# A change to a kernel

A Trainium2 kernel in raw Bass. Each change is traced through the code before it is run; then its result is given, and at the end why.

## The inputs

From the reference program:

~~~python
D_MODEL = 1024
BATCH = 1
SEQ = 1024
DEPTH = 2
DEC_BATCH = 1
DEC_SEQ = 32
PAST_LEN = 2048
CHUNK = 64
A_HEADS = 4
A_HEAD_DIM = 64
A_WIDTH = A_HEADS * A_HEAD_DIM
A_CHUNK = 128
B_HEADS = 8
B_KV_HEADS = 2
HEAD_DIM = 64
B_WIDTH = B_HEADS * HEAD_DIM
B_KV_WIDTH = B_KV_HEADS * HEAD_DIM
IDX_HEADS = 4
IDX_DIM = 64
TOPK_MAX = 256
Q_BLOCK = 128
ROPE_THETA = 10000.0
C_GROUPS = 4
C_WIDTH = 256
CONV_WIDTH = 31
MIX_WIDTH = A_WIDTH + B_WIDTH + C_WIDTH
D_FF = -(-(8 * D_MODEL) // (3 * 256)) * 256
N_MOD = 6
EPS = 1e-6
IN_SIZES = (2 * A_WIDTH, B_WIDTH, B_KV_WIDTH, B_KV_WIDTH, IDX_HEADS * IDX_DIM, IDX_DIM, IDX_HEADS, 2 * C_WIDTH)
N_IN = 2 * A_WIDTH + B_WIDTH + 2 * B_KV_WIDTH + IDX_HEADS * IDX_DIM + IDX_DIM + IDX_HEADS + 2 * C_WIDTH
kernel_name = 'hybrid_streaming_encoder_step'
_drawn_inputs = setup_inputs
def setup_inputs(seed: int = 0) -> dict:
    key = jax.random.key(seed)
    kk = jax.random.split(key, 26)
    nrm = lambda k, shape, s: jax.random.normal(k, shape, jnp.float32) * s
    return {
        'x_prompt': nrm(kk[0], (BATCH, SEQ, D_MODEL), 1.0),
        'x_sample': nrm(kk[1], (DEC_BATCH, DEC_SEQ, D_MODEL), 1.0),
        'cache_k': nrm(kk[2], (DEPTH, DEC_BATCH, PAST_LEN, B_KV_HEADS, HEAD_DIM), 1.0),
        'cache_v': nrm(kk[3], (DEPTH, DEC_BATCH, PAST_LEN, B_KV_HEADS, HEAD_DIM), 1.0),
        'cache_kidx': nrm(kk[4], (DEPTH, DEC_BATCH, PAST_LEN, IDX_DIM), 1.0),
        'state_conv': nrm(kk[5], (DEPTH, DEC_BATCH, CONV_WIDTH - 1, C_WIDTH), 0.5),
        'c_prompt': nrm(kk[6], (BATCH, D_MODEL), 1.0),
        'c_sample': nrm(kk[7], (DEC_BATCH, D_MODEL), 1.0),
        'w_ada': nrm(kk[8], (DEPTH, D_MODEL, N_MOD * D_MODEL), 0.5 * D_MODEL ** -0.5),
        'b_ada': nrm(kk[9], (DEPTH, N_MOD * D_MODEL), 0.01),
        'g_norm1': 1.0 + nrm(kk[10], (DEPTH, D_MODEL), 0.01),
        'g_norm2': 1.0 + nrm(kk[11], (DEPTH, D_MODEL), 0.01),
        'w_in': nrm(kk[12], (DEPTH, D_MODEL, N_IN), D_MODEL ** -0.5),
        'w_spatial': nrm(kk[13], (DEPTH, A_HEADS, A_CHUNK, A_CHUNK), A_CHUNK ** -0.5),
        'b_spatial': 1.0 + nrm(kk[14], (DEPTH, A_HEADS, A_CHUNK), 0.1),
        'w_dw': nrm(kk[15], (DEPTH, CONV_WIDTH, C_WIDTH), CONV_WIDTH ** -0.5),
        'b_dw': nrm(kk[16], (DEPTH, C_WIDTH), 0.01),
        'g_cnorm': 1.0 + nrm(kk[17], (DEPTH, C_WIDTH), 0.01),
        'w_out': nrm(kk[18], (DEPTH, MIX_WIDTH, D_MODEL), MIX_WIDTH ** -0.5),
        'w_gate': nrm(kk[19], (DEPTH, D_MODEL, D_FF), D_MODEL ** -0.5),
        'w_up': nrm(kk[20], (DEPTH, D_MODEL, D_FF), D_MODEL ** -0.5),
        'w_down': nrm(kk[21], (DEPTH, D_FF, D_MODEL), D_FF ** -0.5),
        'g_final': 1.0 + nrm(kk[22], (D_MODEL,), 0.01),
    }
def setup_inputs(seed=0):
    import zlib
    import numpy as np
    out = dict(_drawn_inputs(seed))
    spreads = {}
    factors = {'b_ada': 3.325,
     'g_norm1': 4.915,
     'g_norm2': 8.0,
     'b_spatial': 3.802,
     'b_dw': 8.0,
     'g_cnorm': 8.0,
     'g_final': 5.646}
    for name, (base, spread) in spreads.items():
        noise = np.random.default_rng([zlib.crc32(name.encode()), seed]).standard_normal(out[name].shape)
        drawn = base * np.exp(spread * noise) if base else spread * noise
        out[name] = __import__('jax').numpy.asarray(drawn.astype(out[name].dtype))
    for name, factor in factors.items():
        out[name] = (out[name] * factor).astype(out[name].dtype)
    return out
~~~

## The kernel

This version passes the check below. Parts that the changes do not touch are left out, as marked.

~~~python
from contextlib import ExitStack
import numpy as np
import concourse.bass as bass
from concourse import mybir
ALU = mybir.AluOpType
ACT = mybir.ActivationFunctionType
AX = mybir.AxisListType
F32 = mybir.dt.float32
F32R = mybir.dt.float32r
BF16 = mybir.dt.bfloat16
U32 = mybir.dt.uint32
P = 128
D = 1024
KD = D // P
SEQ, DEC, PAST = 1024, 32, 2048
TOK = SEQ + DEC
# ... lines 17 to 19 left out
QB = SEQ // P
# ... lines 21 to 32 left out
SEARCHED = list(range(2, QB))
WIDTHS = [(i + 1) * P for i in SEARCHED] + [SAMPLE_KEYS]
# ... lines 35 to 46 left out
L_UNITS = [(i, b, c, min(512, (i + 1) * P - c)) for i in range(QB) for b in range(4) for c in range(0, (i + 1) * P, 512)]
S_UNITS = [(i, kb) for i in range(QB) for kb in range(i + 1)]
N_L, N_S = len(L_UNITS), len(S_UNITS)
ORDER = [u for i in range(-1, QB) for u in
# ... lines 51 to 74 left out
assert sum(SEARCH_AFTER.values()) == BITS
assert sum(SEARCH_IN.values()) + sum(len(at) for at in SEARCH_BEHIND.values()) == BITS
# ... lines 77 to 85 left out
TILE = TOK * 4
# ... lines 87 to 93 left out
class Signal:
    def __init__(self, sem, per_layer, first=0):
        self.sem, self.per_layer, self.first = sem, per_layer, first
    def at(self, l, n):
        assert not isinstance(n, int) or isinstance(l, int) or n + self.first > 0
        return l * self.per_layer + (n + self.first)
def build(nc, a, o):
    a, o = dict(a), dict(o)
    with ExitStack() as ctx:
        def signal(name, per_layer, first=0):
            return Signal(ctx.enter_context(nc.semaphore(name)), per_layer, first)
        base = nc.sbuf_base + (-nc.sbuf_base) % 64
        end = nc.sbuf_usable_end
        def place(name, off, shape, dt):
            size = int(np.prod(shape[1:])) * (2 if dt == BF16 else 4)
            assert base + off + size <= end, (name, base + off + size - end)
            return nc.alloc_sbuf_tensor_at(name, shape, dt, offset=base + off)
        X_O = 0
        H_O = X_O + KD * TILE
        RING_O = H_O + 2 * KD * (TILE + 8)
        R_O = RING_O + 5 * 4096
        x = place("x", X_O, [P, KD, TOK], F32)
        h_hi = place("h_hi", H_O, [P, KD, TOK], F32R)
        h_lo = place("h_lo", H_O + KD * TILE, [P, KD, TOK], F32R)
        u_hi = place("u_hi", H_O, [P, KD, TOK + 2], F32R)
        u_lo = place("u_lo", H_O + KD * (TILE + 8), [P, KD, TOK + 2], F32R)
        mix = place("mix", H_O, [P, KD, TOK], F32)
        W_O = H_O + KD * TILE
# ... lines 122 to 127 stand in the diff
        cy = place("cy", X_O + 4 * TILE, [P, 2, TOK], F32)
        sg = place("sg", X_O + 4 * TILE + 2 * HPW * 4, [P, TOK], F32)
        wsp = place("wsp", X_O + 5 * TILE + 2 * HPW * 4, [P, 4, P], F32)
        assert X_O + 5 * TILE + 2 * HPW * 4 + 2048 <= H_O
        w_raw = place("w_raw", RING_O, [P, KD, P], F32)
        w_hi = [place(f"w_hi{s}", RING_O + 4096 * (1 + s), [P, KD, P], F32R) for s in range(2)]
# ... lines 134 to 139 stand in the diff
        CW_O = R_O + 2 * HPW * 4
        cw = [place(f"cw{s}", CW_O + s * 4096, [P, 8, P], F32) for s in range(CONV_SLOTS)]
        kic = place("kic", CW_O + 8192, [P, PAST], F32)
        assert CW_O + CONV_SLOTS * 4096 <= R_O + 6 * TILE
        qi = place("qi", R_O + 6 * TILE, [P, 2, TOK], F32)
        ki = place("ki", R_O + 8 * TILE, [P, TOK], F32)
        notsel = place("notsel", R_O + 6 * TILE, [P, SC_AT[-1]], BF16)
        SC_O = R_O + 9 * TILE
        score = place("score", SC_O, [P, SC_AT[-1]], F32)
        kcache = place("kcache", SC_O, [P, PAST], F32)
        vcache = place("vcache", SC_O + PAST * 4, [P, PAST // P, 2, P], F32)
        Z_O = SC_O + SC_AT[-1] * 4
        ada_row = [place(f"ada_row{s}", Z_O + s * 2048, [2, 4 * P], F32) for s in range(2)]
        swapped = place("swapped", Z_O, [P, TOK], F32)
        wiT = place("wiT", Z_O + ZB, [P, TOK], F32)
        co = place("co", Z_O + ZB, [P, SEQ // CB + 1, CB], F32)
        st_tmp = place("st_tmp", Z_O + ZB, [P, TOK], F32)
        rank = place("rank", Z_O, [P, SEQ], F32)
        rank_samp = place("rank_samp", SC_O, [P, SAMPLE_KEYS], F32)
        CS_O = Z_O + 2 * ZB
        cossin = place("cossin", CS_O, [P, 2, TOK], F32)
        negmax = place("negmax", CS_O, [P, 8, P], F32R)
        recip = place("recip", CS_O + 4096, [64, 2, 512], F32)
        ada_later = [place(f"ada_later{s}", X_O + s * 4096, [P, D], F32) for s in range(ADA_SLOTS)]
        ada_junk = place("ada_junk", X_O + ADA_SLOTS * 4096, [P, D], F32)
# ... lines 165 to 167 left out
        sq = [place(f"sq{s}", H_O + (KD + 5 + s) * TILE, [P, TOK], F32) for s in range(2)]
        sumsq = place("sumsq", H_O + (KD + 7) * TILE, [P, TOK], F32)
        sq2 = [place("sq2_0", Z_O + ZB, [P, TOK], F32), place("sq2_1", CS_O, [P, TOK], F32)]
        sumsq2 = place("sumsq2", CS_O + TILE, [P, TOK], F32)
        hf = [place(f"hf{s}", R_O + (4 + s) * TILE, [P, TOK], F32) for s in range(4)]
        m_hi = place("m_hi", R_O, [P, KD, TOK], F32R)
        m_lo = place("m_lo", R_O + KD * TILE, [P, KD, TOK], F32R)
        a_hi = place("a_hi", R_O, [P, GROUPS[0], TOK], F32R)
        a_lo = place("a_lo", R_O + GROUPS[0] * TILE, [P, GROUPS[0], TOK], F32R)
        gate_f = place("gate_f", R_O + 2 * GROUPS[0] * TILE, [P, TOK], F32)
        act_f = place("act_f", R_O + (2 * GROUPS[0] + 1) * TILE, [P, TOK], F32)
        at = [CS_O + 2 * TILE]
# ... lines 180 to 188 left out
        ones_r = small("ones_r", [P, P], F32R)
        neg_ident = small("neg_ident", [P, 4, P], BF16)
# ... lines 191 to 195 left out
        wi = small("wi", [P, QB + 1, 4], F32)
# ... lines 197 to 219 left out
        ps = ctx.enter_context(nc.psum_tensor("ps", [P, 8, 512], F32))
# ... lines 221 to 233 left out
        DMA = 16
# ... lines 235 to 238 left out
        vec_loaded = signal("vec_loaded", DMA)
        rot_loaded = signal("rot_loaded", DMA)
        wsp_loaded = signal("wsp_loaded", DMA)
# ... lines 242 to 252 left out
        ada_loaded = [signal(f"ada_loaded{s}", 24 * DMA) for s in range(2)]
# ... lines 254 to 265 left out
        w_loaded = signal("w_loaded", STRIPS * DMA)
# ... lines 267 to 276 left out
        kv_rot = signal("kv_rot", 5)
        ki_twice = signal("ki_twice", DMA)
        ki_stored = signal("ki_stored", DMA)
        kv_stored = signal("kv_stored", 2 * DMA)
# ... lines 281 to 283 left out
        kic_loaded = signal("kic_loaded", 2 * DMA)
# ... lines 285 to 289 left out
        x_saved = signal("x_saved", DMA, -DMA)
        x_back = [signal(f"x_back{s}", 4 * DMA) for s in range(2)]
        hp_edges = signal("hp_edges", 1)
        state_loaded = signal("state_loaded", 2 * DMA)
        hp_ready = signal("hp_ready", 2)
        hp_turned = signal("hp_turned", 2)
        cy_ready = signal("cy_ready", 2)
        conv_stored = signal("conv_stored", 2 * DMA)
        cw_loaded = [signal(f"cw_loaded{s}", CONV_LOADS // CONV_SLOTS * DMA) for s in range(CONV_SLOTS)]
        cw_used = signal("cw_used", CONV_LOADS)
        conv_taken = signal("conv_taken", CONV_LOADS // 2)
        gated = signal("gated", 2)
        st_mean = signal("st_mean", 5)
        st_cent = signal("st_cent", 5)
        st_sq = signal("st_sq", 5)
        st_var = signal("st_var", 5)
        st_rstd = signal("st_rstd", 5)
        st_done = signal("st_done", 5)
        av_stored = signal("av_stored", DMA)
        vaug_ones = signal("vaug_ones", 1)
        vn_turned = signal("vn_turned", 2)
# ... lines 311 to 316 stand in the diff
        s_ready = signal("s_ready", N_L)
        s_taken = signal("s_taken", N_L)
        nm_ready = signal("nm_ready", QB + 1)
        st_ready = signal("st_ready", N_S + N_SS)
        p_ready = signal("p_ready", N_S + N_SS)
        pv_used = signal("pv_used", N_S + N_SS)
        recip_ready = signal("recip_ready", QB + 1)
        o_taken = signal("o_taken", QB + 1)
        kv_cached = signal("kv_cached", 3 * DMA)
        ss_ready = signal("ss_ready", N_SL)
        ss_taken = signal("ss_taken", N_SL)
        c_ready = signal("c_ready", 2)
        m_hi_ready = signal("m_hi_ready", KD)
        m_ready = signal("m_ready", KD)
        x_mixed = signal("x_mixed", KD)
        gate_scaled = signal("gate_scaled", FF, 1)
        up_scaled = signal("up_scaled", FF, 1)
        silu_ready = signal("silu_ready", FF)
        act_ready = signal("act_ready", FF)
# ... lines 336 to 344 left out
        assert G_ADA[-1] + 2 * GROUPS[-1] + 1 == 48
        DOTS = [(n, i, c, min(512, (i + 1) * P - c), hp) for n, i in enumerate(SEARCHED)
                for c in range(0, (i + 1) * P, 512) for hp in range(2)]
        assert len(DOTS) == N_DOTS
        samp_chunks = SAMPLE_CHUNKS
        def settle(eng):
            eng.sem_inc(carried.sem, 1)
        def keep_warm(n, bank):
            for _ in range(n):
                nc.tensor.matmul(ps[:, bank, :], notsel_diag[:], neg_ident[:], start=True, stop=True)
# ... lines 355 to 357 left out
        def _(sp):
# ... lines 359 to 365 left out
            def load_later(n0, n1):
                for n in range(n0, n1):
                    if n >= ADA_SLOTS:
                        sp.wait_ge(later_used.sem, n - ADA_SLOTS + 1)
                    settle(sp)
                    sp.dma_start(ada_later[n % ADA_SLOTS][:], a["w_ada"][DEPTH - 1, ADA_FIRST + n]).then_inc(later_loaded[n % ADA_SLOTS].sem, 16)
            for l in range(DEPTH):
                def load_strip(j, src, nk=KD):
                    sp.wait_ge(w_ready.sem, w_ready.at(l, j))
                    settle(sp)
                    sp.dma_start(w_raw[:, 0:nk, :], src).then_inc(w_loaded.sem, 16)
                def load_ada(m, slot):
                    sp.wait_ge(ada_used.sem, ada_used.at(l, m - 1))
                    settle(sp)
# ... lines 380 to 384 left out
                settle(sp)
# ... lines 386 to 393 left out
                for j in range(IN_STRIPS):
# ... lines 395 to 402 left out
                    if j == S_QI1:
                        sp.wait_ge(h_even.sem, h_even.at(l, KD // 2))
                        sp.wait_ge(h_odd.sem, h_odd.at(l, KD // 2))
                        settle(sp)
                        for e in range(2):
                            sp.dma_start(kic[64 * e:64 * e + 64, :], a["kidx"][l]).then_inc(kic_loaded.sem, 16)
                    if j == S_QI1 + 1:
                        sp.wait_ge(idx_rot.sem, idx_rot.at(l, 1))
                        sp.dma_start(ki[64:128, :], ki[0:64, :]).then_inc(ki_twice.sem, 16)
                        settle(sp)
# ... lines 413 to 416 left out
                        settle(sp)
# ... lines 418 to 423 left out
                    if j == 9:
                        sp.wait_ge(hp_ready.sem, hp_ready.at(l, 2))
                        settle(sp)
                        sp.dma_start(o["cp"][l], hp[:, :, HP0 + SEQ - CW + 1:HP0 + SEQ]).then_inc(conv_stored.sem, 16)
                        sp.dma_start(o["cs"][l], hp[:, :, HPW - CW + 1:HPW]).then_inc(conv_stored.sem, 16)
                        sp.wait_ge(dots_ready.sem, dots_ready.at(l, N_DOTS + 5))
                        settle(sp)
                        for n in range(2, 4):
                            load_conv(n)
                    if 10 <= j <= 12:
                        for n in range(4 * (j - 9), 4 * (j - 8)):
                            load_conv(n)
                    if j == S_Q2:
                        sp.wait_ge(kv_rot.sem, kv_rot.at(l, 1))
                        settle(sp)
                        sp.dma_start(o["k"][l], k[:]).then_inc(kv_stored.sem, 16)
                        sp.dma_start(o["v"][l], vT[:]).then_inc(kv_stored.sem, 16)
                    if j == S_Q3:
                        sp.wait_ge(st_done.sem, st_done.at(l, ST_SAMPLED + 1))
                        settle(sp)
                        sp.dma_start(o["av"][l], gv[:, :, SEQ:TOK]).then_inc(av_stored.sem, 16)
# ... lines 445 to 450 stand in the diff
                if l == 0:
                    load_later(ADA_STRIPS, ADA_STRIPS + 3)
                else:
                    for d in range(4):
                        bring_back(d)
                sp.wait_ge(sel_ready.sem, sel_ready.at(l, NSRCH))
                settle(sp)
                sp.dma_start(kcache[:], a["kcache"][l]).then_inc(kv_cached.sem, 16)
                sp.wait_ge(v_ones.sem, v_ones.at(l, 1))
                settle(sp)
                for n in range(2):
                    sp.dma_start(vcache[:, :, n, 0:HD], a["vcache"][l, :, :, n]).then_inc(kv_cached.sem, 16)
                load_strip(FIRST_OUT + 1, a["w_out"][l, 1])
                if l == 0:
                    load_later(ADA_STRIPS + 3, ADA_LATER)
                    sp.wait_ge(later_used.sem, ADA_LATER)
# ... lines 467 to 472 stand in the diff
                def load_gate(n):
                    if l == 0:
                        if n == 0:
                            sp.wait_ge(pv_used.sem, pv_used.at(l, N_S + N_SS))
                        else:
                            sp.wait_ge(gate_used.sem, n)
                        settle(sp)
                        sp.dma_start(ada_gate[0][:], a["w_ada"][DEPTH - 1, 48 - KD + n]).then_inc(gate_loaded.sem, 16)
                for j in range(2, OUT_STRIPS):
                    load_strip(FIRST_OUT + j, a["w_out"][l, j])
                    load_gate(j - 2)
                for e in range(2):
                    load_strip(FIRST_FF + e, a["w_up"][l, 0, e])
                    load_gate(KD - 2 + e)
                for g, nf in enumerate(GROUPS):
                    if g:
                        for e in range(2):
                            load_strip(G_STRIP[g] + e, a["w_up"][l, G_BLOCK[g], e])
# ... lines 491 to 510 left out
        def _(pool):
            for l in range(DEPTH):
                def split_lo(j, slot):
                    pool.wait_ge(w_hi_ready.sem, w_hi_ready.at(l, j + 1))
                    nc.gpsimd.tensor_tensor(w_lo[slot][:], w_raw[:], w_hi[slot][:].bitcast(F32), ALU.subtract)\
                        .then_inc(w_ready.sem, 1)
                def rotate(n):
# ... lines 518 to 523 left out
                    nc.gpsimd.tensor_tensor(dst, dst, swapped[0:rows, :], ALU.add).then_inc((idx_rot if n < 3 else kv_rot).sem, 1)
# ... lines 525 to 530 left out
                for kk in range(1, KD, 2):
                    pool.wait_ge(h_hi_ready.sem, h_hi_ready.at(l, kk + 1))
                    nc.gpsimd.tensor_tensor(h_lo[:, kk, :], hf[kk % 4][:], h_hi[:, kk, :].bitcast(F32), ALU.subtract)\
# ... lines 534 to 540 left out
                for j in range(2, IN_STRIPS):
                    split_lo(j, j % 2)
                    if j - 2 in STATS_IN:
                        scale(STATS_IN[j - 2])
                    if j - 2 in ROTATED:
                        rotate(ROTATED.index(j - 2))
                    if j == S_QI1 + 2:
                        pool.wait_ge(wsp_loaded.sem, wsp_loaded.at(l, 16))
                        settle(pool)
                        nc.gpsimd.affine_select(out=wsp[:], in_=wsp[:], compare_op=ALU.is_ge, fill=0.0, base=0,
                                                pattern=[[0, 4], [1, P]], channel_multiplier=-1).then_inc(wsp_masked.sem, 1)
                    if j - 2 in (S_CG0, S_CG1):
                        m = (S_CG0, S_CG1).index(j - 2)
                        pool.wait_ge(z_act.sem, z_act.at(l, COPIED.index(j - 2) + 1))
                        for dst, t0, n in ((HP0, 0, SEQ), (HPS, SEQ, DEC)):
                            last = nc.gpsimd.tensor_tensor(hp[:, m, dst:dst + n], hp[:, m, dst:dst + n], sg[:, t0:t0 + n], ALU.mult)
                        last.then_inc(hp_ready.sem, 1)
                scale(STATS_IN[S_Q2])
                rotate(6)
                rotate(7)
                pool.wait_ge(w_used.sem, w_used.at(l, IN_STRIPS))
# ... lines 562 to 570 stand in the diff
                with pool.Fori(0, (STRIPS - FIRST_OUT - 2) // 2) as n:
                    for e in range(2):
                        split_lo(n * 2 + (FIRST_OUT + 2 + e), e)
        @block.scalar
        def _(act):
            def power(dst, src, exponent, bias, scale, view=lambda v: v):
                nc.scalar.activation(view(dst), src, ACT.Ln, bias=bias, scale=scale)
                act.drain()
                return nc.scalar.activation(dst, dst, ACT.Exp, scale=exponent)
            def square(kk, e, into=sq):
                nc.scalar.activation(into[e][:], x[:, kk, :], ACT.Square).then_inc(sq_ready.sem, 1)
            def find_rstd(l):
                nc.scalar.preload_act_table_set(LN_EXP)
                act.wait_ge(rms_summed.sem, rms_summed.at(l, 1))
                for at in (ps[:, 6:8, :], ps[:, 5, 0:DEC]):
                    nc.scalar.activation(at, at, ACT.Ln, bias=eps[:, 0:1], scale=1.0 / D)
                act.drain()
                for at in (ps[:, 6:8, :], ps[:, 5, 0:DEC]):
                    last = nc.scalar.activation(at, at, ACT.Exp, scale=-0.5)
                last.then_inc(rstd_ready.sem, 1)
            def norm(l):
# ... lines 592 to 594 left out
                for kk in range(KD):
# ... lines 596 to 601 left out
                    if kk % 2:
                        act.drain()
                        last = nc.scalar.copy(h_hi[:, kk, :], hf[kk % 4][:])
                    last.then_inc(h_hi_ready.sem, 1)
            def split_hi(l, j, slot):
# ... lines 607 to 611 left out
                nc.scalar.copy(w_hi[slot][:], w_raw[:]).then_inc(w_hi_ready.sem, 1)
# ... lines 613 to 618 left out
            def ada_row_out(n):
# ... lines 620 to 622 left out
                nc.scalar.copy(ada_row[n % 2][:], ps[0:2, n % 2, :]).then_inc(ada0_row.sem, 1)
# ... lines 624 to 638 left out
            for l in range(DEPTH):
# ... lines 640 to 672 left out
                def turned(m):
                    act.wait_ge(vn_turned.sem, vn_turned.at(l, m + 1))
                    if m == 1:
                        act.wait_ge(sp_ready.sem, sp_ready.at(l, 1))
                    nc.scalar.copy(vnat[:, 0:QB, :], ps[:, 6:8, :])
                    nc.scalar.copy(vnat[0:DEC, QB, :], ps[0:DEC, 5, 0:P]).then_inc(vn_ready.sem, 1)
                searched = 0
                for j in range(IN_STRIPS):
                    bank = strip_bank(j)
                    if j == S_KIW:
                        act.wait_ge(w_used.sem, w_used.at(l, j + 1))
                        nc.scalar.copy(as3(wiT[64:68, :]), ps[64:68, bank:bank + NT, 0:TW]).then_inc(wi_rows.sem, 1)
                    if j in COPIED:
                        act.wait_ge(w_used.sem, w_used.at(l, j + 1))
                        if j in (S_CA0, S_CA1):
# ... lines 688 to 690 left out
                            nc.scalar.copy(hp[:, m, HP0:HP0 + 2 * TW].rearrange("p (a b) -> p a b", a=2), ps[:, bank:bank + 2, 0:TW])
                            nc.scalar.copy(hp[:, m, HP0 + 2 * TW:HP0 + SEQ], ps[:, bank + 2, 0:SEQ - 2 * TW])
                            nc.scalar.copy(hp[:, m, HPS:HPW], ps[:, bank + 2, SEQ - 2 * TW:TW]).then_inc(z_act.sem, 1)
# ... lines 694 to 697 left out
                        elif j == S_V:
                            nc.scalar.copy(as3(vT[:]), tiles3(bank)).then_inc(z_act.sem, 1)
# ... lines 700 to 704 left out
                    if j == S_AU1:
                        nc.scalar.preload_act_table_set(LN_EXP)
                    for n in range(*PAIRS_IN.get(j + 1, (0, 0))):
                        relu_step(n, 2, DOTS[n][3])
                    if j + 1 == SAMPLE_IN:
                        for c in range(5):
                            if c >= 1:
                                act.wait_ge(samp_sum.sem, samp_sum.at(l, c))
                            relu_step(N_DOTS + c, 1, samp_chunks[c][1])
                    if j in STATS_IN:
                        deviation(STATS_IN[j])
                    if j + 1 in STATS_IN:
                        square_centred(STATS_IN[j + 1])
                    if j == IN_STRIPS - 1:
                        turned(0)
                    if j in SEARCH_AFTER:
                        with act.Fori(searched, searched + SEARCH_AFTER[j]) as b:
                            count(b, [n for n in ON_ACT if n < PSRCH])
# ... lines 723 to 728 stand in the diff
                    nc.scalar.copy(vaug[:, 0:QB, n, 0:HD],
                                   ps[:, 6:8, :].rearrange("p a (b n d) -> p (a b) n d", n=2, d=HD)[:, :, n, :])
                    last = nc.scalar.copy(vaug[0:DEC, QB, n, 0:HD], ps[0:DEC, 5, HD * n:HD * n + HD])
                last.then_inc(v_ready.sem, 1)
                for m in range(2):
# ... lines 734 to 739 stand in the diff
                        nc.scalar.copy(m_hi[:, kk, :], mix[:, kk, :]).then_inc(m_hi_ready.sem, 1)
                def reciprocals(i, units, bank, w):
                    act.wait_ge(pv_used.sem, pv_used.at(l, units))
                    nc.scalar.activation(recip[:, :, 0:w], ps[64:128, bank:bank + 2, 0:w], ACT.Ln)
                    act.drain()
                    nc.scalar.activation(recip[:, :, 0:w], recip[:, :, 0:w], ACT.Exp, scale=-1.0)\
                        .then_inc(recip_ready.sem, 1)
                def exponentials(t, rows, bank, w):
                    act.wait_ge(st_ready.sem, st_ready.at(l, t + 1))
                    if t >= 2:
                        act.wait_ge(pv_used.sem, pv_used.at(l, t - 1))
                    nc.scalar.activation(probs[t % 2][0:rows, :, 0:w], ps[0:rows, bank:bank + 2, 0:w], ACT.Exp, scale=HD ** -0.5)\
                        .then_inc(p_ready.sem, 1)
                for t, (i, kb) in enumerate(S_UNITS):
                    if kb == 0:
                        for _ in range(SEARCH_IN.get(i + 1, 0)):
                            count(searched, [PSRCH])
                            searched += 1
                    exponentials(t, P, PLACE["S", t], 512)
                    if kb in SEARCH_BEHIND.get(i, ()):
                        count(searched, [PSRCH])
                        searched += 1
                    if kb == i:
                        reciprocals(i, t + 1, 2, 512)
                assert searched == 2 * BITS
                act.wait_ge(gated.sem, gated.at(l, 2))
                mixed_hi(M_ORDER[0:2])
                for t, (c, w) in enumerate(SAMPLE_CHUNKS):
                    rows = min(P, w)
                    exponentials(N_S + t, rows, SAMPLE_PAIRS[t % 2], w // rows * P)
                mixed_hi(M_ORDER[2:4])
                reciprocals(QB, N_S + N_SS, 3, P)
                act.wait_ge(o_taken.sem, o_taken.at(l, QB + 1))
# ... lines 773 to 792 left out
                for g, nf in enumerate(GROUPS):
                    with act.Fori(0, nf) as f:
# ... lines 795 to 802 left out
                        nc.scalar.copy(a_hi[:, f, :], act_f[:]).then_inc(a_hi_ready.sem, 1)
# ... lines 804 to 815 left out
        def _(pe):
# ... lines 817 to 866 left out
            for l in range(DEPTH):
# ... lines 868 to 874 left out
                def dots(n):
# ... lines 876 to 878 left out
                    for e in range(2):
                        r = slice(64 * e, 64 * e + 64)
                        last = nc.tensor.matmul(ps[:, 6 + e, 0:w], qi[r, pr, i * P:(i + 1) * P], ki[r, c:c + w], start=True, stop=True)
                    last.then_inc(dots_ready.sem, 1)
                def sample_dots(c):
# ... lines 884 to 887 left out
                    settle(pe)
                    for e in range(2):
                        r = slice(64 * e, 64 * e + 64)
                        keys = kic[r, 512 * c:512 * c + 512] if c < 4 else ki[r, SEQ:TOK]
                        last = nc.tensor.matmul(ps[r, 6, 0:w], qi_samp[r, :], keys, start=True, stop=True)
# ... lines 893 to 900 left out
                def convolve(n):
# ... lines 902 to 909 left out
                    settle(pe)
# ... lines 911 to 940 left out
                for j in range(IN_STRIPS):
# ... lines 942 to 970 left out
                    if j == S_QI1:
                        pe.wait_ge(mod_ready.sem, mod_ready.at(l, 1))
                        settle(pe)
                        for b in range(QB + 1):
                            n = P if b < QB else DEC
# ... lines 976 to 981 left out
                for m in range(2):
# ... lines 983 to 987 left out
                    for c in range(QB):
# ... lines 989 to 997 left out
                    for c in range(QB):
                        nc.tensor.matmul(ps[:, c // 2, (c % 2) * 256:(c % 2 + 1) * 256], vnat[:, c, :],
                                         wsp[:, 2 * m:2 * m + 2, :], start=True, stop=True)
                    nc.tensor.matmul(ps[:, 4, 0:2 * DEC], vnat[0:DEC, QB, :], wsp[0:DEC, 2 * m:2 * m + 2, 0:DEC],
                                     start=True, stop=True).then_inc(sp_ready.sem, 1)
                for c in range(QB):
                    nc.tensor.transpose(ps[:, 6 + c // 4, (c % 4) * P:(c % 4 + 1) * P], vT[:, c * P:(c + 1) * P], ident)
                nc.tensor.transpose(ps[0:DEC, 5, 0:P], vT[:, SEQ:TOK], ident).then_inc(v_turned.sem, 1)
                pe.wait_ge(sp_taken.sem, sp_taken.at(l, 2))
                pe.wait_ge(kv_rot.sem, kv_rot.at(l, 5))
                def masked(i, kb):
                    return i in SEARCHED or kb == i
                def selection(i, c0, w):
                    if i in SEARCHED:
                        s0 = SC_AT[SEARCHED.index(i)]
                        return notsel[:, s0 + c0:s0 + c0 + w]
                    assert c0 == i * P
                    return notsel_diag[:]
                def pair_free(unit):
                    if unit in IN_PLACE_BEFORE:
# ... lines 1018 to 1023 stand in the diff
                    bank = PLACE["L", s]
                    if i in SEARCHED and (b, c) == (0, 0):
# ... lines 1026 to 1038 stand in the diff
                    if kb == 0:
# ... lines 1040 to 1053 stand in the diff
                    if kb == 0 and i >= 1:
                        pe.wait_ge(o_taken.sem, o_taken.at(l, i))
                    pe.wait_ge(p_ready.sem, p_ready.at(l, t + 1))
                    for n in range(2):
                        last = nc.tensor.matmul(ps[:, 2 + n, :], vaug[:, kb, n, :], probs[t % 2][:, n, :], start=(kb == 0),
                                                stop=(kb == i))
                    last.then_inc(pv_used.sem, 1)
                late = None
                for at, (kind, n) in enumerate(ORDER):
                    if at == 1:
                        pe.wait_ge(v_ready.sem, v_ready.at(l, 1))
                    if kind == "L":
                        logits(n)
                    else:
                        st(n)
                    if late is not None:
                        pv(late)
                    late = n if kind == "S" else None
                pv(late)
# ... lines 1073 to 1075 left out
                pe.wait_ge(p_ready.sem, p_ready.at(l, N_S))
                settle(pe)
                for c, (c0, w) in enumerate(SAMPLE_CHUNKS):
# ... lines 1079 to 1083 left out
                    for n in range(2):
                        r = slice(64 * n, 64 * n + 64)
# ... lines 1086 to 1091 left out
                def sst(t):
# ... lines 1093 to 1095 left out
                    if t == 0:
                        keep_warm(WARM_SAMPLED, 7)
                        pe.wait_ge(nm_ready.sem, nm_ready.at(l, QB + 1))
                    if t >= 2:
                        pe.wait_ge(p_ready.sem, p_ready.at(l, N_S + t - 1))
                        settle(pe)
                    for kb in range(w // rows):
                        cols = slice(kb * P, (kb + 1) * P)
                        key0 = c0 + kb * rows
                        for n in range(2):
                            r = slice(64 * n, 64 * n + 64)
                            keys = kcache[r, key0:key0 + rows] if c0 < PAST else k[r, SEQ:TOK]
                            nc.tensor.matmul(ps[0:rows, bank + n, cols], keys, q[r, :, SEQ:TOK], start=(kb == 0), stop=False)
                    for kb in range(w // rows):
                        cols = slice(kb * P, (kb + 1) * P)
                        key0 = sample_at + c0 + kb * rows
# ... lines 1112 to 1114 left out
                    for n in range(2):
                        last = nc.tensor.matmul(ps[0:rows, bank + n, 0:w // rows * P], ones_r[:, 0:rows],
                                                negmax[:, n, :].unsqueeze(1).to_broadcast([P, w // rows, P]), start=False, stop=True)
                    last.then_inc(st_ready.sem, 1)
                def spv(t):
                    c0, w = SAMPLE_CHUNKS[t]
                    rows = min(P, w)
                    if t == 0:
                        pe.wait_ge(o_taken.sem, o_taken.at(l, QB))
                    pe.wait_ge(p_ready.sem, p_ready.at(l, N_S + t + 1))
                    for kb in range(w // rows):
                        for n in range(2):
                            vals = vcache[:, c0 // P + kb, n, :] if c0 < PAST else vaug[0:DEC, QB, n, :]
                            last = nc.tensor.matmul(ps[:, 3 + n, 0:P], vals, probs[(N_S + t) % 2][0:rows, n, kb * P:(kb + 1) * P],
                                                    start=(c0 + kb == 0), stop=(c0 >= PAST))
                    last.then_inc(pv_used.sem, 1)
# ... lines 1131 to 1136 left out
                pe.wait_ge(o_taken.sem, o_taken.at(l, QB + 1))
# ... lines 1138 to 1167 left out
        def _(dve):
            def norm(l, final=False):
# ... lines 1170 to 1183 left out
                for kk in range(KD + 2):
# ... lines 1185 to 1196 left out
                    if not final and kk >= 2 and kk % 2 == 0:
                        dve.wait_ge(h_hi_ready.sem, h_hi_ready.at(l, kk - 1))
                        for c, (t0, t1) in enumerate(((0, SEQ), (SEQ, TOK))):
                            last = nc.vector.scalar_tensor_tensor(
                                out=h_lo[:, kk - 2, t0:t1], in0=hf[(kk - 2) % 4][:, t0:t1], scalar=mod[:, 0, kk - 2, c:c + 1],
                                in1=h_hi[:, kk - 2, t0:t1].bitcast(F32), op0=ALU.add, op1=ALU.subtract)
# ... lines 1203 to 1241 left out
            nc.vector.tensor_copy(ones_r[:], ones)
            for b in range(4):
                nc.vector.tensor_scalar(neg_ident[:, b, :], ident, -BIG, None, ALU.mult)
# ... lines 1245 to 1265 left out
            for l in range(DEPTH):
# ... lines 1267 to 1360 left out
                def centre(s):
                    dve.wait_ge(st_mean.sem, st_mean.at(l, s + 1))
                    for src, _, mean in stat_parts(s):
                        last = nc.vector.tensor_tensor(src, src, mean, ALU.subtract)
# ... lines 1365 to 1387 left out
                settle(dve)
                for j in range(IN_STRIPS):
# ... lines 1390 to 1399 left out
                    elif j in (S_Q0, S_Q1, S_Q2, S_Q3):
                        rotate(bank, P, q[:, j - S_Q0, :], (kv_rot, j - S_Q0 + 1))
                    if j == S_QI1:
# ... lines 1403 to 1405 left out
                        nc.vector.tensor_copy(wi[:, 0:QB, :], ps[:, 6, 0:4 * QB].rearrange("p (b h) -> p b h", h=4))
                        nc.vector.tensor_copy(wi[0:DEC, QB, :], ps[0:DEC, 6, 4 * QB:4 * QB + 4])
                        dve.drain()
                        for r, h in enumerate((0, 2, 1, 3)):
                            nc.vector.tensor_copy(wcol[DEC * r:DEC * (r + 1), :], wi[0:DEC, QB, h:h + 1])
# ... lines 1411 to 1431 left out
                    if j == 6:
                        for sn, i in enumerate(SEARCHED):
# ... lines 1434 to 1458 left out
                assert searched == BITS
                def gate_rows(m):
                    dve.wait_ge(sp_ready.sem, sp_ready.at(l, m + 1))
                    for e in range(2):
                        r = slice(64 * e, 64 * e + 64)
                        bias = vec[r, V_BS + P * m:V_BS + P * (m + 1)]
                        prod = ps[r, 0:4, :].rearrange("p a (b e t) -> p (a b) e t", e=2, t=P)[:, :, e, :]
                        nc.vector.tensor_tensor(mix[r, m, 0:SEQ].rearrange("p (c t) -> p c t", t=P), prod,
                                                bias.unsqueeze(1).to_broadcast([64, QB, P]), ALU.add)
# ... lines 1468 to 1471 left out
                dve.wait_ge(kv_rot.sem, kv_rot.at(l, 5))
# ... lines 1473 to 1497 left out
                def spread(n, of):
                    nc.vector.scalar_tensor_tensor(out=negmax[:, 0:n, :], in0=ident.unsqueeze(1).to_broadcast([P, n, P]), scalar=-1.0,
# ... lines 1500 to 1515 left out
                for i in range(QB - 1):
# ... lines 1517 to 1520 left out
                    if i < NSRCH - 1:
                        assert i < 2 or SC_AT[i] >= WIDTHS[i]
# ... lines 1523 to 1529 left out
                    if i + 1 == QB - 1:
                        assert searched == 2 * BITS
                        finish_search(PSRCH, NSRCH)
                        select(PSRCH, rank_samp, lambda: diagonals(QB - 1)).then_inc(sel_ready.sem, 1)
                    else:
                        diagonals(i + 1)
                    if i == 1:
                        dve.wait_ge(ki_stored.sem, ki_stored.at(l, 16))
                        settle(dve)
# ... lines 1539 to 1543 left out
                output(QB - 2, 2, P, (QB - 2) * P, (QB - 1) * P)
                if l == 0:
                    modulate_later(ADA_STRIPS, half)
                output(QB - 1, 2, P, (QB - 1) * P, QB * P)
# ... lines 1548 to 1554 left out
                dve.wait_ge(st_ready.sem, st_ready.at(l, N_S))
                spread(2, smax_s[:, :, N_SL])
                def mixed_lo(rows):
                    for kk in rows:
                        dve.wait_ge(m_hi_ready.sem, m_hi_ready.at(l, max(M_ORDER.index(kk) + 1, 2)))
                        nc.vector.tensor_tensor(m_lo[:, kk, :], mix[:, kk, :], m_hi[:, kk, :].bitcast(F32), ALU.subtract)\
# ... lines 1561 to 1565 left out
                output(QB, 3, DEC, SEQ, TOK)
# ... lines 1567 to 1579 left out
                settle(dve)
# ... lines 1581 to 1584 left out
                nc.vector.tensor_tensor(u_lo[:, :, TOK:TOK + 2], mod[:, 3, :, :], u_hi[:, :, TOK:TOK + 2].bitcast(F32), ALU.subtract)
                with dve.Fori(0, KD // 2) as d:
                    for e in range(2):
# ... lines 1588 to 1591 left out
                        for c, (t0, t1) in enumerate(((0, SEQ), (SEQ, TOK))):
                            last = nc.vector.scalar_tensor_tensor(
                                out=u_lo[:, d * 2 + e, t0:t1], in0=x[:, d * 2 + e, t0:t1], scalar=gain[:, 1, d * 2 + e, c:c + 1],
                                in1=u_hi[:, d * 2 + e, t0:t1].bitcast(F32), op0=ALU.mult, op1=ALU.subtract)
# ... lines 1596 to 1605 left out
                for g, nf in enumerate(GROUPS):
                    with dve.Fori(0, nf) as f:
# ... lines 1608 to 1620 left out
                        nc.vector.tensor_tensor(a_lo[:, f, :], act_f[:], a_hi[:, f, :].bitcast(F32), ALU.subtract)\
# ... lines 1622 to 1648 left out
def kernel(**inputs):
# ... lines 1650 to 1665 left out
    def strips(w, kb):
        return w.reshape(DEPTH, kb, P, -1, P).transpose(0, 3, 2, 1, 4)
# ... lines 1668 to 1674 left out
    assert vec.shape[2] == V_COLS
# ... lines 1676 to 1735 left out
~~~

## The check

Each version is built for the chip and then run in the instruction-level simulator with its race detector on. The run must end, and the outputs must be finite and agree with the reference within bounds. A version can fail by a data race, a semaphore race, a deadlock, NaN or inf, wrong values, a read of memory that it has not written, or a refusal by the build. The simulator fills memory that was never written with NaN and refuses most reads of bytes that still belong to an earlier tile. The race detector takes semaphore waits and drains, with what follows from them, as order. Queue order serves between TensorE's matmuls and transposes, except in the row-tile case below; on another engine it does not order a compute instruction's write after an earlier compute instruction's read, whatever the distance. It also counts as data races, when nothing orders them, two engines on one PSUM bank and 32-partition quadrant, reads included; two matmuls from different row tiles of one tiling mode into one bank and quadrant; and two Pool instructions in which different Q7 cores both read or both write the same 16 partitions, the cores being counted from each operand's start partition. A wait on an engine's compute instruction covers its earlier compute instructions. Most reads of SBUF or PSUM bytes last written under another tensor's name are refused, padding included.

## Change 1, to the kernel above

~~~diff
--- before.py
+++ after.py
@@ -122,6 +122,11 @@
         vaug = place("vaug", W_O, [P, QB + 1, 2, P], F32)
         PT_O = W_O + (QB + 1) * 2 * P * 4
         vnat = place("vnat", PT_O, [P, QB + 1, P], F32)
+        k_lo = place("k_lo", PT_O + 4608, [P, SEQ], F32R)
+        k_two = [place(f"k_two{n}", PT_O + 4608 + 4096 * (1 + n), [P, SEQ], F32R) for n in range(2)]
+        q_two = {i: place(f"q_two{i}", off, [P, 2, 4, P], F32R) for i, off in
+                 [(2, PT_O + 4608 + 3 * 4096), (3, PT_O)] + [(i, X_O + 4 * TILE + (i - 4) * 4096) for i in range(4, QB)]}
+        assert PT_O + 4608 + 4 * 4096 <= RING_O
         gv = place("gv", X_O, [P, 2, TOK], F32)
         gu = place("gu", X_O + 2 * TILE, [P, 2, TOK], F32)
         hp = place("hp", X_O + 4 * TILE, [P, 2, HPW], F32)
@@ -134,6 +139,7 @@
         w_lo = [place(f"w_lo{s}", RING_O + 4096 * (3 + s), [P, KD, P], F32R) for s in range(2)]
         w_ada0 = [place(f"w_ada0_{s}", o, [P, 4, D], F32) for s, o in enumerate((H_O, H_O + 16384, H_O + 32768, R_O))]
         q = place("q", R_O, [P, 4, TOK], F32)
+        q_lo = place("q_lo", R_O, [P, 4, TOK], F32R)
         k = place("k", R_O + 4 * TILE, [P, TOK], F32)
         vT = place("vT", R_O + 5 * TILE, [P, TOK], F32)
         hT = place("hT", R_O, [P, 2, HPB, CB], F32)
@@ -311,6 +317,12 @@
         vn_ready = signal("vn_ready", 2)
         sp_ready = signal("sp_ready", 2)
         sp_taken = signal("sp_taken", 2)
+        k_high = signal("k_high", 1)
+        k_low = signal("k_low", 1)
+        k_doubled = signal("k_doubled", 2 * DMA)
+        q_high = signal("q_high", len(SEARCHED))
+        q_low = signal("q_low", len(SEARCHED))
+        q_doubled = signal("q_doubled", 2 * len(SEARCHED) * DMA)
         v_turned = signal("v_turned", 1)
         v_ones = signal("v_ones", 1)
         v_ready = signal("v_ready", 1)
@@ -445,6 +457,19 @@
                 load_strip(FIRST_OUT, a["w_out"][l, 0])
                 def bring_back(d):
                     sp.dma_start(x[:, d, :], a["x"][:, d, :] if l == 0 else a["xs"][:, d, :]).then_inc(x_back[d // 4].sem, 16)
+                def double_queries(i):
+                    sp.wait_ge(q_high.sem, q_high.at(l, i - 1))
+                    settle(sp)
+                    sp.dma_start(q_two[i][64:128, 0].bitcast(F32), q_two[i][0:64, 0].bitcast(F32)).then_inc(q_doubled.sem, 16)
+                    sp.dma_start(q_two[i][0:64, 1].bitcast(F32), q_two[i][64:128, 1].bitcast(F32)).then_inc(q_doubled.sem, 16)
+                double_queries(2)
+                double_queries(3)
+                sp.wait_ge(k_low.sem, k_low.at(l, 1))
+                settle(sp)
+                sp.dma_start(k_two[0][64:128, :].bitcast(F32), k_lo[0:64, :].bitcast(F32)).then_inc(k_doubled.sem, 16)
+                sp.dma_start(k_two[1][0:64, :].bitcast(F32), k_lo[64:128, :].bitcast(F32)).then_inc(k_doubled.sem, 16)
+                for i in range(4, QB):
+                    double_queries(i)
                 sp.wait_ge(gated.sem, gated.at(l, 2))
                 sp.wait_ge(av_stored.sem, av_stored.at(l, 16))
                 settle(sp)
@@ -467,6 +492,7 @@
                     for d in range(4):
                         bring_back(d)
                 sp.wait_ge(c_ready.sem, c_ready.at(l, 2))
+                sp.wait_ge(pv_used.sem, pv_used.at(l, N_S))
                 settle(sp)
                 for d in range(4, KD):
                     bring_back(d)
@@ -562,9 +588,29 @@
                 nc.gpsimd.memset(vaug[:, :, :, HD:P], 1.0).then_inc(vaug_ones.sem, 1)
                 split_lo(FIRST_OUT, 0)
                 scale(STATS_IN[S_Q3])
-                for m in range(2):
+                def gate(m):
                     pool.wait_ge(sp_taken.sem, sp_taken.at(l, m + 1))
                     nc.gpsimd.tensor_tensor(mix[:, m, :], mix[:, m, :], gu[:, m, :], ALU.mult).then_inc(gated.sem, 1)
+                def queries_low(i):
+                    pool.wait_ge(q_high.sem, q_high.at(l, i - 1))
+                    at = slice(i * P, (i + 1) * P)
+                    pool.drain()
+                    for n in range(2):
+                        r = slice(64 * n, 64 * n + 64)
+                        last = nc.gpsimd.tensor_tensor(q_lo[r, :, at], q[r, :, at], q_two[i][r, n].bitcast(F32), ALU.subtract)
+                    last.then_inc(q_low.sem, 1)
+                    pool.drain()
+                gate(0)
+                pool.wait_ge(k_high.sem, k_high.at(l, 1))
+                pool.drain()
+                for n in range(2):
+                    r = slice(64 * n, 64 * n + 64)
+                    last = nc.gpsimd.tensor_tensor(k_lo[r, :], k[r, 0:SEQ], k_two[n][r, :].bitcast(F32), ALU.subtract)
+                last.then_inc(k_low.sem, 1)
+                queries_low(2)
+                gate(1)
+                for i in range(3, QB):
+                    queries_low(i)
                 pool.wait_ge(sel_ready.sem, sel_ready.at(l, NSRCH))
                 nc.gpsimd.memset(vcache[:, :, :, HD:P], 1.0).then_inc(v_ones.sem, 1)
                 split_lo(FIRST_OUT + 1, 1)
@@ -723,6 +769,19 @@
                         searched += SEARCH_AFTER[j]
                 split_hi(l, FIRST_OUT, 0)
                 turned(1)
+                def queries_high(i):
+                    for n in range(2):
+                        r = slice(64 * n, 64 * n + 64)
+                        last = nc.scalar.copy(q_two[i][r, n], q[r, :, i * P:(i + 1) * P])
+                    last.then_inc(q_high.sem, 1)
+                act.wait_ge(kv_rot.sem, kv_rot.at(l, 5))
+                for n in range(2):
+                    r = slice(64 * n, 64 * n + 64)
+                    last = nc.scalar.copy(k_two[n][r, :], k[r, 0:SEQ])
+                last.then_inc(k_high.sem, 1)
+                queries_high(2)
+                act.wait_ge(sp_ready.sem, sp_ready.at(l, 2))
+                queries_high(3)
                 act.wait_ge(vaug_ones.sem, vaug_ones.at(l, 1))
                 act.wait_ge(v_turned.sem, v_turned.at(l, 1))
                 for n in range(2):
@@ -734,6 +793,9 @@
                     act.wait_ge(st_done.sem, st_done.at(l, ST_CONV + m + 1))
                     nc.scalar.activation(mix[:, 6 + m, :], cy[:, m, :], ACT.Silu, scale=vec[:, V_GCN + m:V_GCN + m + 1])\
                         .then_inc(c_ready.sem, 1)
+                act.drain()
+                for i in range(4, QB):
+                    queries_high(i)
                 nc.scalar.preload_act_table_set(LN_EXP)
                 def mixed_hi(rows):
                     for kk in rows:
@@ -1018,6 +1080,12 @@
                         kind, n = IN_PLACE_BEFORE[unit]
                         taken = s_taken if kind == "L" else p_ready
                         pe.wait_ge(taken.sem, taken.at(l, n + 1))
+                def rounded(i):
+                    if i == SEARCHED[0]:
+                        pe.wait_ge(k_doubled.sem, k_doubled.at(l, 32))
+                    pe.wait_ge(q_doubled.sem, q_doubled.at(l, 32 * (i - 1)))
+                    pe.wait_ge(q_low.sem, q_low.at(l, i - 1))
+                    settle(pe)
                 def logits(s):
                     i, b, c, w = L_UNITS[s]
                     pair_free(("L", s))
@@ -1026,13 +1094,25 @@
                         if i == SEARCHED[0]:
                             keep_warm(WARM_SELECT, bank)
                         pe.wait_ge(sel_ready.sem, sel_ready.at(l, SEARCHED.index(i) + 1))
-                    for n in range(2):
-                        nc.tensor.matmul(ps[:, bank + n, 0:w], q[64 * n:64 * n + 64, b, i * P:(i + 1) * P],
-                                         k[64 * n:64 * n + 64, c:c + w], start=True, stop=False)
-                    m0 = c if i in SEARCHED else i * P
-                    for n in range(2):
-                        last = nc.tensor.matmul(ps[:, bank + n, m0 - c:w], neg_ident[:, 0, :], selection(i, m0, c + w - m0),
-                                                start=False, stop=True)
+                    if i in SEARCHED:
+                        if (b, c) == (0, 0):
+                            rounded(i)
+                        for n in range(2):
+                            nc.tensor.matmul(ps[:, bank + n, 0:w], q_two[i][:, n, b, :], k_two[n][:, c:c + w], start=True, stop=False)
+                        for n in range(2):
+                            nc.tensor.matmul(ps[:, bank + n, 0:w], neg_ident[:, 0, :], selection(i, c, w), start=False, stop=False)
+                        for n in range(2):
+                            r = slice(64 * n, 64 * n + 64)
+                            last = nc.tensor.matmul(ps[:, bank + n, 0:w], q_lo[r, b, i * P:(i + 1) * P], k_two[n][r, c:c + w],
+                                                    start=False, stop=True)
+                    else:
+                        for n in range(2):
+                            nc.tensor.matmul(ps[:, bank + n, 0:w], q[64 * n:64 * n + 64, b, i * P:(i + 1) * P],
+                                             k[64 * n:64 * n + 64, c:c + w], start=True, stop=False)
+                        m0 = i * P
+                        for n in range(2):
+                            last = nc.tensor.matmul(ps[:, bank + n, m0 - c:w], neg_ident[:, 0, :], selection(i, m0, c + w - m0),
+                                                    start=False, stop=True)
                     last.then_inc(s_ready.sem, 1)
                 def st(t):
                     i, kb = S_UNITS[t]
@@ -1040,14 +1120,23 @@
                         pe.wait_ge(nm_ready.sem, nm_ready.at(l, i + 1))
                     pair_free(("S", t))
                     bank = PLACE["S", t]
+                    keys, queries = slice(kb * P, (kb + 1) * P), slice(i * P, (i + 1) * P)
                     for n in range(2):
-                        nc.tensor.matmul(ps[:, bank + n, :], k[64 * n:64 * n + 64, kb * P:(kb + 1) * P],
-                                         q[64 * n:64 * n + 64, :, i * P:(i + 1) * P], start=True, stop=False)
+                        r = slice(64 * n, 64 * n + 64)
+                        if i in SEARCHED:
+                            nc.tensor.matmul(ps[:, bank + n, :], k_two[n][:, keys], q_two[i][:, n, :, :], start=True, stop=False)
+                        else:
+                            nc.tensor.matmul(ps[:, bank + n, :], k[r, keys], q[r, :, queries], start=True, stop=False)
                     if masked(i, kb):
                         for n in range(2):
                             nc.tensor.matmul(ps[:, bank + n, :], selection(i, kb * P, P), neg_ident[:], start=False, stop=False)
                     for n in range(2):
-                        last = nc.tensor.matmul(ps[:, bank + n, :], ones_r[:], negmax[:, 4 * n:4 * n + 4, :], start=False, stop=True)
+                        last = nc.tensor.matmul(ps[:, bank + n, :], ones_r[:], negmax[:, 4 * n:4 * n + 4, :], start=False,
+                                                stop=i not in SEARCHED)
+                    if i in SEARCHED:
+                        for n in range(2):
+                            r = slice(64 * n, 64 * n + 64)
+                            last = nc.tensor.matmul(ps[:, bank + n, :], k_two[n][r, keys], q_lo[r, :, queries], start=False, stop=True)
                     last.then_inc(st_ready.sem, 1)
                 def pv(t):
                     i, kb = S_UNITS[t]
~~~

### Trace

1. The diff, hunk by hunk.
 - Placement: `k_lo`, `k_two[0..1]`, `q_two[2..7]` (F32R) in SBUF after `vaug`, over `vnat`, and at `X_O + 4 * TILE`.
 - `q_lo`: an F32R name on the bytes of `q`.
 - Semaphores: `k_high`, `k_low`, `k_doubled` (32 a layer), `q_high` and `q_low` (6), `q_doubled` (192).
 - SP: 14 doubling DMAs a layer; an added wait on `pv_used` before x rows 4 to 7 return.
 - Pool: `gate` becomes a function; `k_lo` and `q_lo` subtractions, with drains.
 - Scalar: copies `k_two`, `q_two`, in two places.
 - PE: `rounded`; `logits` and `st` get an F32R form for i = 2..7.

2. Addresses, relative to `base`. TILE = 1056*4 = 4224, H_O = 33792, RING_O = 33792 + 67712 = 101504, W_O = 67584. `vaug` takes 9216, so PT_O = 76800 and `vnat` ends at 81408. `k_lo` is 81408..85504, `k_two` 85504..93696, `q_two[2]` 93696..97792, below RING_O. `q_two[3]` is 76800..80896, inside `vnat`. `q_two[4..7]` is 16896..33280, below H_O, over `cy`, `hp`, `sg`, `wsp`. The placement of `probs`, `ada_gate` and the value of ADA_SLOTS are left out.

3. Does Scalar overwrite `h_lo` (67584..101376) while PE reads it? `turned(1)` waits for `vn_turned` 2, issued by PE after the strip loop. A wait covers PE's earlier instructions, so the strip reads are finished. Pool's `k_lo` write follows through `k_high`. Closed.

4. `q_two[3]` over `vnat`: `act.wait_ge(sp_ready.sem, sp_ready.at(l, 2))` precedes `queries_high(3)`. That count is on the last spatial matmul of m = 1, the last printed reader of `vnat`. It also covers the `wsp` reads that `q_two[7]` needs finished.

5. `q_two[4..7]` over `cy`: Scalar waits for `st_done` at ST_CONV + 1 and + 2, reads `cy` in the two Silu activations, then runs `act.drain()`. The drain orders its own reads before the new writes. The waits of the `cy` writer on the `hp` stores are left out. At the other end, `sp.wait_ge(pv_used.sem, pv_used.at(l, N_S))` precedes `bring_back(4..7)`. The last `pv` follows the last `st`, so PE has read every `q_two` by then. Could that wait block SP from something PE needs first? The `kcache` and `vcache` loads stand before it, and the output strips from `FIRST_OUT + 2` on stand after it, so it closes.

6. `q_lo` in place over `q`: `queries_low(i)` waits for `q_high` i - 1, so Scalar's read of columns i*128 to i*128 + 127 is done. PE now reads `q` only for i = 0, 1 (columns 0..255) and the sample (1024..1055). `q_lo` covers 256..1023. No printed later reader meets the other name.

7. Pool cores: the n = 1 subtraction starts at partition 64, so its core 0 serves partitions 64 to 79, which core 4 serves in a 128-partition op. Is each boundary drained? `gate(0)` is followed by `pool.drain()` before `k_lo`; `queries_low` drains before and after; `gate(1)` stands after the trailing drain of `queries_low(2)`; the `vcache` memset after that of `queries_low(7)`. Within a pair the partitions are disjoint. Closed.

8. Arithmetic. `k_two[0]` is k_hi on 0..63 and, by DMA, k_lo on 64..127; `k_two[1]` is the reverse. `q_two[i][:, n]` holds q_hi in both halves. The K=128 product is q_hi*(k_hi + k_lo), and the K=64 one adds q_lo*k_hi. Only q_lo*k_lo is dropped. Both matmul operands are F32R in each new product. In `st`, i = 2, kb = 0: start on the first product, then mask, then negmax with `stop=False`, then the q_lo product with stop. Every group opens and closes once.

9. PSUM row tiles: the new K=64 matmul for n uses row tile 64n into bank + n only. The two row tiles meet different banks, and the other matmuls of the group have 128 rows, another tiling mode. No pair of the forbidden kind is printed.

10. Deadlock: SP's `double_queries(3)` needs `sp_ready` 2 through Scalar; PE reaches that from `turned(1)` and DVE's `gate_rows(0)`, neither of which needs a later SP instruction. `k_low` needs `split_lo(FIRST_OUT, 0)`, whose strip is loaded just before the new SP code. `q_high` 3 to 6 needs `vaug_ones`, `v_turned` and `st_done`, all issued before the waits on them could block. It closes on the printed lines.

11. Doubling semaphores. `k_doubled` gets two DMAs of 16, and PE waits for 32, the layer's full total. Only all increments meet that.

12. `q_doubled`: `double_queries(2)` starts two DMAs of 16, then `double_queries(3)` waits for `sp.wait_ge(q_high.sem, ...)` at 2 and starts two more on the same semaphore. PE waits in `rounded(2)` for `q_doubled.at(l, 32 * (i - 1))`, which is 32 at l = 0. Does anything hold the i = 3 DMAs until PE has passed 32, or until the i = 2 DMAs have landed? SP's only condition is `q_high` 2, raised by Scalar after `sp_ready` 2, and PE raises that before its first `logits`. SP never waits for `q_doubled`, and `settle` only increments `carried`. Nothing does.

13. So four DMAs can be in flight while PE waits for 32. The i = 3 pair may supply 16 of them with one i = 2 DMA still writing. The Trainium skill says under DMA that completion is not FIFO per issuing engine, and that two DMAs in flight on one semaphore let a wait pass before the earlier has fully landed; it asks for one semaphore per in-flight slot. Being on one SP queue therefore does not help.

14. A middle trip and the last. At i = 5 the wait is for 128, and the DMAs of i = 6 need only `q_high` 5, which needs nothing that PE issues after its `rounded` waits; the same ambiguity. At i = 7 the wait is for 192, the layer's total, so that one is exact. In layer 1 the counts start at 192 and the pattern repeats.

15. Does PE's `sel_ready` wait for SEARCHED[0], or `k_doubled`, exclude it? `k_doubled` 32 shows only that SP issued the k DMAs after the q pairs; issue is not completion. `sel_ready` is DVE's and no printed line ties it to the `q_doubled` DMAs. `q_low` waits for none of the `q_doubled` DMAs either. The fault stays open on every schedule as an unordered pair, whether or not the simulated timing lets the values arrive.

16. Weighing. Space, overlays, Pool cores, arithmetic and order of waits close. The fault is the partial wait on `q_doubled` at i = 2 in layer 0, which increments of the i = 3 DMAs can meet. A data race on `q_two[2][0:64, 1]` is its consequence, since the same wait should have ordered PE's read. The forecast is a semaphore race at `rounded(2)`.

Verdict before the run: it fails with a semaphore race (chance of passing: 10 in 100).

### Result

The version failed with a semaphore race.

~~~text
SemaphoreRace: PE (I-5820) waits for semaphore $194 q_doubled >= 96, which can be met by SP (I-327) (incremented it to 80), SP (I-328) (incremented it to 96) and also by SP (I-339) (incremented it to 176), SP (I-340) (incremented it to 192): on hardware the wait may pass after either.
~~~

## Trying a fix

Steps 12 to 14 found this. The message shows it at i = 4: `rounded(4)` waits for 32 * 3 = 96, I-327 and I-328 are that pair (80, 96), and I-339 and I-340 are the i = 7 pair (176, 192). SP must order each pair after the earlier ones.

~~~diff
--- before.py
+++ after.py
@@ -460,4 +460,6 @@
                 def double_queries(i):
                     sp.wait_ge(q_high.sem, q_high.at(l, i - 1))
+                    if i > SEARCHED[0]:
+                        sp.wait_ge(q_doubled.sem, q_doubled.at(l, 32 * (i - 2)))
                     settle(sp)
                     sp.dma_start(q_two[i][64:128, 0].bitcast(F32), q_two[i][0:64, 0].bitcast(F32)).then_inc(q_doubled.sem, 16)
~~~

Before pair i, SP waits for 32 * (i - 2), everything issued so far in the layer, so that wait is exact. Later increments then follow those that each PE wait counts. Layer 1 is held behind `pv_used`. The DMAs waited for need nothing further, so no deadlock is added, and no semaphore or space either. The remaining risk is a second fault in the left-out placements or waits, such as those around `hp`, `probs` and `ada_junk`. Chance of passing: 77 in 100.

The patched version passed the check.

The run confirms that the patched version passes in the simulator; it was not run on a chip. The patch cures the fault with more order than needed: each pair after the first waits until the earlier pairs have landed, which gives up their overlap on the SP queue. The try's "SP must order each pair after the earlier ones" is too strong: a semaphore for each block, declared beside `q_high` and used in `double_queries` and `rounded`, would also make each wait exact.

## Why change 1 failed

A wait at a partial count of DMA increments, if the waiting engine does not already know that count to be met, is safe only if each increment that it did not count is ordered after the wait or after the increments that it counted. The Trainium skill's DMA page adds that two DMAs in flight on one semaphore can let a wait pass before the earlier data has landed.

Before the change no doubling DMA of `q` or `k` existed: PE read `q` and `k` directly, behind `kv_rot`. A chip would be exposed too: the DMA page reports stale partitions measured on trn2 from such sharing.

The trace in hindsight. The forecast of a semaphore race on `q_doubled` was right. Steps 12 and 13 named its mechanism: nothing makes the pairs wait for one another. Step 14 extended this to a middle trip, i = 5 and its 128; the message names i = 4 and its 96, open in the same way.

Step 16 is false in place: "a semaphore race at `rounded(2)`". The wait reported is that of `rounded(4)`. Step 15 set `k_doubled` aside too quickly: in `rounded(2)` PE first waits for its full 32, and SP issues those DMAs after the i = 2 and 3 pairs. A DMA's increment lands only after the earlier writes of the same SDMA engine, so if all these 64-partition copies run on the same 16 engines, that wait covers both pairs, and 32 and 64 are already met; the case of step 13, an i = 2 DMA still writing as PE passes 32, and the data race on `q_two[2]` in step 16 would then not arise. This would make 96 the first wait left open, which fits the message, but no run shows it.

The pass of the patched version shows that no second fault was hidden that the check could find. The left-out waits of the `cy` writer in step 5, and the value of HPW on which `q_two[7]` over `wsp` in step 4 rests, were still not read.

To carry over. When a change lets several DMAs in flight increment one semaphore, check that each wait asks for the total of all increments that may have been issued by then; if it asks for a partial count while later DMAs may already be issued, a later one can meet it, unless the waiting engine already knows that count to be met, or the later one's increments are ordered after the wait or after those that the wait counts.
